# A change to a kernel

A Trainium2 kernel in raw Bass. Each change is traced through the code before it is run; then its result is given, and at the end why.

## The inputs

From the reference program:

~~~python
D_MODEL = 1024
BATCH = 1
SEQ = 128
DEPTH = 2
DEC_BATCH = 1
DEC_SEQ = 512
PAST_LEN = 128
GRID_W = 64
HEAD_DIM = 64
N_HEADS_A = 8
N_KV_HEADS = 2
Q_PER_KV = N_HEADS_A // N_KV_HEADS
N_HEADS_R = 8
D_ATTN = N_HEADS_A * HEAD_DIM
D_KV = N_KV_HEADS * HEAD_DIM
D_RWKV = N_HEADS_R * HEAD_DIM
WINDOW = 128
BLOCK = 128
ROPE_BASE = 10000.0
DECAY_RANK = 64
ICLR_RANK = 64
GATE_RANK = 128
CONV_W = 3
DECAY_SCALE = 0.606531
GN_EPS = 64e-5
N_KEYS = 128
N_EXPERTS = N_KEYS * N_KEYS
PEER_HEADS = 8
PEER_TOPK = 16
D_QUERY = 256
HALF_Q = D_QUERY // 2
PEER_CHUNK = 128
N_MOD = 6
EPS = 1e-6
NEG_INF = -1e30
D_IN = D_ATTN + 2 * D_KV + 3 * D_RWKV + 2 * DECAY_RANK + 2 * ICLR_RANK + GATE_RANK
kernel_name = "hybrid_dit_swa_rwkv7_peer_step"
~~~

The reference program's inputs, by name, type and shape:

~~~text
x_prompt: float32 [1, 128, 1024]
x_sample: float32 [1, 512, 1024]
cache_k: float32 [1, 2, 128, 2, 64]
cache_v: float32 [1, 2, 128, 2, 64]
state_rwkv: float32 [1, 2, 2, 8, 64, 64]
c: float32 [1, 1024]
c_ctx: float32 [1024]
w_mod: float32 [2, 1024, 6144]
b_mod: float32 [2, 6144]
norm1: float32 [2, 1024]
norm2: float32 [2, 1024]
w_in: float32 [2, 1024, 2688]
q_norm: float32 [2, 64]
k_norm: float32 [2, 64]
sink: float32 [2, 8]
conv_rkv: float32 [2, 3, 1536]
w0: float32 [2, 2, 512]
w2: float32 [2, 2, 64, 512]
a0: float32 [2, 2, 512]
a2: float32 [2, 2, 64, 512]
g2: float32 [2, 128, 512]
k_k: float32 [2, 512]
k_a: float32 [2, 512]
r_k: float32 [2, 8, 64]
ln_x_g: float32 [2, 512]
ln_x_b: float32 [2, 512]
w_out: float32 [2, 1024, 1024]
w_query: float32 [2, 1024, 2048]
sub_keys: float32 [2, 2, 128, 128]
expert_u: float32 [2, 16384, 1024]
expert_v: float32 [2, 16384, 1024]
~~~

## The kernel

This version passes the check below. Parts that the changes do not touch are left out, as marked.

~~~python
from contextlib import ExitStack, contextmanager
import numpy as np
import concourse.bass as bass
from concourse import mybir
F32 = mybir.dt.float32
F32R = mybir.dt.float32r
BF16 = mybir.dt.bfloat16
U32 = mybir.dt.uint32
ALU = mybir.AluOpType
ACT = mybir.ActivationFunctionType
AX = mybir.AxisListType
P = 128
D = 1024
KB = D // P
CTX, LAT = 128, 512
T = CTX + LAT
TILES = T // P
HALF = T // 2
LAYERS = 2
HD = 64
HEADS = 8
D_R = 512
RB = D_R // P
IN_BLOCKS = 21
Q_BLOCKS = 16
OUT_BLOCKS = 8
W_BLOCKS = IN_BLOCKS + OUT_BLOCKS + Q_BLOCKS
Z_K, Z_V, Z_RKV, Z_WD, Z_AD, Z_GD = 4, 5, 6, 18, 19, 20
# ... lines 29 to 31 left out
GN_EPS = 64e-5
DECAY = 0.606531
CHUNK = 64
CHUNKS = T // CHUNK
# ... lines 36 to 38 left out
FIRST_SEM = 110
SEGMENTS = ((0, 0, CTX), (1, CTX, T))
# ... lines 41 to 49 left out
def stage(nc, *names):
    sems = [nc.alloc_semaphore(n, num=FIRST_SEM + i) for i, n in enumerate(names)]
    with nc.Block(name="stage_" + names[0], no_gpsimd_drain=True) as block:
        yield (block, *sems)
    nc.all_engine_barrier(sems_to_clear=range(FIRST_SEM, FIRST_SEM + len(sems)))
    for sem in sems:
        nc.release_semaphore(sem)
class Names:
    pass
class Chain:
    def __init__(self, eng, sem, base=0):
        self.eng, self.sem, self.base, self.n = eng, sem, base, 0
# ... lines 62 to 65 left out
    def mark(self, ins):
        self.n += 1
        ins.then_inc(self.sem, 1)
        return self.base + self.n
# ... lines 70 to 80 left out
            def _(sp):
                for dst, src in ((s.x, s.d["x_in"]), (cond, s.d["cond"]), (s.ones, s.d["ones"]), (s.blk, s.d["blk"]),
                                 (s.ident, s.d["ident"])):
                    sp.dma_start(dst[:], src).then_inc(loaded, 16)
                sp.wait_ge(loaded, 80)
            @block.scalar
            def _(act):
                act.wait_ge(loaded, 80)
                nc.scalar.activation(tanh_c[:], cond[:], ACT.Tanh, scale=0.5).then_inc(tanhed, 1)
            @block.vector
            def _(dve):
                link = Chain(dve, chain)
                dve.wait_ge(loaded, 80)
                dve.wait_ge(tanhed, 1)
                link(nc.vector.tensor_scalar(tanh_c[:], tanh_c[:], 0.5, 0.5, ALU.mult, ALU.add))
                link(nc.vector.tensor_tensor(cond[:], cond[:], tanh_c[:], ALU.mult))
                link(nc.vector.tensor_copy(s.silu_parts[:, :, 0:2], cond[:]))
                nc.vector.tensor_tensor(s.silu_parts[:, :, 2:4], cond[:], s.silu_parts[:, :, 0:2].bitcast(F32),
                                        ALU.subtract)
def modulation(nc, s, layer):
    CH = 4
    N = 48 // CH
    W = CH * P
    U = 3
    with ExitStack() as mem:
        w = mem.enter_context(nc.sbuf_tensor("mod_w", [P, U, KB, W], F32))
        w_hi = mem.enter_context(nc.sbuf_tensor("mod_w_hi", [P, U, KB, W], F32R))
        w_lo = mem.enter_context(nc.sbuf_tensor("mod_w_lo", [P, U, KB, W], F32R))
        rows = mem.enter_context(nc.sbuf_tensor("mod_rows", [4, U, W], F32))
        ps = mem.enter_context(nc.psum_tensor("mod_ps", [4, U, W], F32))
        ps_t = mem.enter_context(nc.psum_tensor("mod_ps_t", [P, 48 * 4], F32))
        with stage(nc, "mod_pv", *["mod_w%d" % u for u in range(U)], "mod_hi", "mod_split", "mod_done", "mod_rows", "mod_turned",
# ... lines 113 to 115 left out
            def _(sp):
                sp.dma_start(s.pv[:], s.d["pv"][bass.ds(layer, 1)].rearrange("a p n -> p (a n)")).then_inc(pv_loaded, 16)
                with sp.Fori(0, N // U) as i:
                    for u in range(U):
                        sp.wait_ge(split, i * U + u + 1)
                        sp.dma_start(w[:, u], s.d["w_mod"][bass.ds(layer * N + i * U + u, 1)]
                                     .rearrange("a p k n -> p (a k) n")).then_inc(w_loaded[u], 16)
            @block.scalar
            def _(act):
                act.sem_inc(rows_ready, U)
                def high(n, turn, u):
                    act.wait_ge(w_loaded[u], turn * 16 + 16)
                    act.wait_ge(done, n + 1)
                    nc.scalar.activation(w_hi[:, u], w[:, u], ACT.Copy).then_inc(hi_ready, 1)
# ... lines 130 to 143 left out
            def _(pe):
                pe.sem_inc(done, U)
                pe.sem_inc(turned, U)
                def product(n, u):
# ... lines 148 to 187 left out
def rms_modulate(nc, s, name, gain, shift, hi, lo):
    with ExitStack() as mem:
        sq = mem.enter_context(nc.sbuf_tensor(name + "_sq", [P, 2, T], F32))
        r = mem.enter_context(nc.sbuf_tensor(name + "_r", [P, T], F32))
        h = mem.enter_context(nc.sbuf_tensor(name + "_h", [P, 3, T], F32))
        ps = mem.enter_context(nc.psum_tensor(name + "_ps", [P, 2, 512], F32))
# ... lines 194 to 208 left out
            def _(pe):
                for kb in range(KB):
                    pe.wait_ge(sq_ready, kb + 1)
                    for q in range(2):
                        last = nc.tensor.matmul(ps[:, q, 0:HALF], s.ones[:], sq[:, kb % 2, q * HALF:(q + 1) * HALF],
                                                start=(kb == 0), stop=(kb == KB - 1))
                    last.then_inc(summed, 1)
# ... lines 216 to 239 left out
def matmul_split(nc, out, w_hi, w_lo, hi, lo, first, last):
    terms = ((w_hi, hi), (w_hi, lo), (w_lo, hi))
    for n, (a, b) in enumerate(terms):
        for q in range(2):
            ins = nc.tensor.matmul(out[:, q, 0:HALF], a, b[:, q * HALF:(q + 1) * HALF],
                                   start=(first and n == 0), stop=(last and n == 2))
    return ins
def project(nc, s, name, layer, first_block, n_blocks, unroll, hi, lo, evacuate, scores=None):
    U = unroll
    with ExitStack() as mem:
        raw = mem.enter_context(nc.sbuf_tensor(name + "_raw", [P, U, KB, P], F32))
        w_hi = mem.enter_context(nc.sbuf_tensor(name + "_whi", [P, U, KB, P], F32R))
        w_lo = mem.enter_context(nc.sbuf_tensor(name + "_wlo", [P, U, KB, P], F32R))
        ps = mem.enter_context(nc.psum_tensor(name + "_ps", [P, U, 2, 512], F32))
# ... lines 254 to 258 left out
            def _(sp):
                with sp.Fori(0, n_blocks // U) as i:
                    for u in range(U):
                        sp.wait_ge(split, i * U + u + 1)
                        sp.dma_start(raw[:, u], s.d["w_blocks"][bass.ds(layer * W_BLOCKS + first_block + i * U + u, 1)]
                                     .rearrange("a p k n -> p (a k) n")).then_inc(loaded[u], 16)
# ... lines 265 to 317 left out
def mixer_input(nc, s, layer, hi, lo, cum):
    order = [Z_AD, Z_WD] + [Z_RKV + 4 + b for b in range(4)] + [Z_RKV + 8 + b for b in range(4)] + \
            [Z_RKV + b for b in range(4)] + [Z_K, 0, 1, 2, 3, Z_V, Z_GD]
    N = len(order)
    FIRST = {name: order.index(n) for name, n in (("k", Z_RKV + 4), ("v", Z_RKV + 8), ("r", Z_RKV), ("qk", Z_K))}
    z, rk = s.z, s.rkv
# ... lines 324 to 330 left out
    def column(name, n):
        return s.pvs(name)[:, n:n + 1]
    def halves(ap):
        return ap.rearrange("p (q n) -> p q n", q=2)
    with ExitStack() as mem:
        def sb(name, shape, dt=F32):
            return mem.enter_context(nc.sbuf_tensor("mi_" + name, shape, dt))
        raw = sb("raw", [P, 2, KB, P])
        w_hi, w_lo = sb("w_hi", [P, 2, KB, P], F32R), sb("w_lo", [P, 2, KB, P], F32R)
# ... lines 340 to 343 left out
        squares = (z[:, Z_WD, :], z[:, Z_AD, :], spare[:, 0:T], spare[:, T:2 * T], z[:, Z_GD, :])
        sel = sb("sel", [P, 52])
        root_k, root_q = z[0:8, Z_GD, :], z[0:10, Z_WD, :]
        wide_k, wide_q = z[0:10, Z_V, :], z[0:10, Z_AD, :]
        ps = mem.enter_context(nc.psum_tensor("mi_ps", [P, 2, 2, 512], F32))
        side = mem.enter_context(nc.psum_tensor("mi_side", [P, 2, 2, 512], F32))
# ... lines 350 to 353 left out
        with stage(nc, *["mi_" + n for n in names]) as (block, *sems):
            e = dict(zip(names, sems))
            w_in = (e["w_in0"], e["w_in1"])
            @block.sync
            def _(sp):
                def load(n):
                    sp.dma_start(raw[:, n % 2], s.d["w_blocks"][bass.ds(layer * W_BLOCKS + order[n], 1)]
                                 .rearrange("a p k n -> p (a k) n")).then_inc(w_in[n % 2], 16)
# ... lines 362 to 377 left out
            def _(pool):
                chunks = running.rearrange("p (c t) -> p c t", c=CHUNKS)
                nc.gpsimd.memset(chunks[:, :, 1:], 1.0)
                nc.gpsimd.memset(chunks[:, :, 0:1], 0.0).then_inc(e["running"], 1)
                nc.gpsimd.memset(cum[:, 0:4, :, 0:1], 0.0).then_inc(e["running"], 1)
                nc.gpsimd.memset(cum[:, 4:8, :, CHUNK:], 0.0).then_inc(e["running"], 1)
                pool.wait_ge(e["v_turned"], TILES)
                pool.wait_ge(e["bonus"], 4)
                nc.gpsimd.memset(value, 0.0)
            @block.tensor
            def _(pe):
                mm, tr = nc.tensor.matmul, nc.tensor.transpose
                def project_block(n):
# ... lines 391 to 413 left out
                def summed(squares, b, n):
# ... lines 415 to 490 left out
            def _(act):
                def high(n):
                    act.wait_ge(w_in[n % 2], n // 2 * 16 + 16)
                    if n >= 2:
                        act.wait_ge(e["done"], n - 1)
                    nc.scalar.activation(w_hi[:, n % 2], raw[:, n % 2], ACT.Copy).then_inc(e["hi"], 1)
                def evacuate(n):
# ... lines 498 to 510 left out
                def rates_a(b):
# ... lines 512 to 515 left out
                    for d in range(2):
                        act.wait_ge(e["rate_tanh"], 2 * b + d + 1)
                        nc.scalar.activation(kmod[d][:, b, :], kmod[d][:, b, :], ACT.Copy, bias=0.5,
                                             scale=0.5).then_inc(e["rate_a"], 1)
# ... lines 520 to 534 left out
                for n in range(N):
# ... lines 536 to 545 left out
                    if 4 <= n < 8:
                        b = n - 4
                        act.wait_ge(e["conv"], b + 1)
                        nc.scalar.activation(z[:, 10 + b, :], rk[:, 4 + b, :], ACT.Square,
                                             scale=column("k_k", b)).then_inc(e["kk_sq"], 1)
# ... lines 551 to 557 left out
                    if n in (13, 14):
                        d = n - 13
                        act.wait_ge(e["kka"], 4 * d + 4)
                        for b in range(4):
                            nc.scalar.activation(kmod[d][:, b, :], kmod[d][:, b, :], ACT.Identity, bias=one_ka[:, b:b + 1],
                                                 scale=column("k_a", b)).then_inc(e["kmod"], 1)
# ... lines 564 to 572 left out
            def _(dve):
                v, link = nc.vector, Chain(dve, e["chain"])
                def low(n):
                    dve.wait_ge(e["hi"], n + 1)
                    v.tensor_tensor(w_lo[:, n % 2], raw[:, n % 2], w_hi[:, n % 2].bitcast(F32),
                                    ALU.subtract).then_inc(e["low"], 1)
# ... lines 579 to 587 left out
                v.tensor_scalar(half0[:, 8:16], s.pvs("w0"), 0.5, None, ALU.mult).then_inc(e["small"], 1)
                low(0)
                low(1)
                for n in range(N):
# ... lines 592 to 596 left out
                    if order[n] in conv_out:
                        dve.wait_ge(e["chain"], at)
                        shifted(order[n], 2).then_inc(e["conv"], 1)
                    if 8 <= n < 12:
                        b = n - 8
                        dve.wait_ge(e["rate_c"], 2 * b + 2)
                        for d in range(2):
                            flat = cum[:, 4 * d + b].rearrange("p c t -> p (c t)")
                            flat = flat if d == 0 else flat[:, ::-1]
                            v.tensor_tensor_scan(flat, running, flat, 0.0, ALU.mult,
                                                 ALU.add).then_inc(e["scanned"], 1)
                    if n == 9:
                        dve.wait_ge(e["kk_summed"], 1)
                        v.tensor_scalar(halves(root_k), side[0:8, 0, :, 0:HALF], EPS, None, ALU.add).then_inc(e["kk_ms"], 1)
                        dve.wait_ge(e["kk_sqrt"], 1)
                        v.reciprocal(root_k, root_k).then_inc(e["kk_root"], 1)
                    if n in (10, 11):
                        for b in (2 * (n - 10), 2 * (n - 10) + 1):
                            dve.wait_ge(e["kk_wide"], b + 1)
                            v.scalar_tensor_tensor(halves(kk[:, b, :]), halves(rk[:, 4 + b, :]), column("k_k", b),
                                                   side[:, 1 - b % 2, :, 0:HALF], ALU.mult, ALU.mult).then_inc(e["kk"], 1)
# ... lines 618 to 628 left out
                                                   ALU.mult, ALU.mult).then_inc(e["y"], 1)
                    if n in (14, 15):
                        d = n - 14
                        dve.wait_ge(e["kmod"], 4 * d + 4)
                        at = link.mark(v.tensor_tensor(kmod[d], kmod[d], rk[:, 4:8, :], ALU.mult))
                    if 15 <= n < 19:
                        b = n - 15
                        if b == 0:
                            dve.wait_ge(e["chain"], at)
                        dve.wait_ge(e["y_summed"], b + 1)
                        v.tensor_tensor(halves(rk[:, 4 + b, :]), side[:, 1 - b % 2, :, 0:HALF], halves(value[:, b, :]),
                                        ALU.mult).then_inc(e["bonus"], 1)
                    if n == 19:
                        dve.wait_ge(e["qk_summed"], 1)
                        v.tensor_scalar(halves(root_q), side[0:10, 0, :, 0:HALF], sel[0:10, 50:51], sel[0:10, 51:52], ALU.mult,
                                        ALU.add).then_inc(e["qk_ms"], 1)
                        dve.wait_ge(e["qk_sqrt"], 1)
                        v.reciprocal(root_q, root_q).then_inc(e["qk_root"], 1)
                for b in range(5):
                    dve.wait_ge(e["qk_wide"], b + 1)
# ... lines 649 to 700 stand in the diff
            return mem.enter_context(nc.sbuf_tensor("at_" + name, shape, F32))
        rope = sb("rope", [P, 2, LAT])
        swap = sb("swap", [P, P])
        rot = sb("rot", [P, 5, LAT])
        k_tiles = sb("k_tiles", [P, 7, P])
        v_tiles = sb("v_tiles", [P, 7, P])
        ck = sb("ck", [P, P])
        cv = sb("cv", [P, P])
        with mem.enter_context(ExitStack()) as inner:
            ps = inner.enter_context(nc.psum_tensor("rope_ps", [P, 5, LAT], F32))
            ps_v = inner.enter_context(nc.psum_tensor("rope_psv", [P, 2, 4 * P], F32))
            with stage(nc, "rope_loaded", "rope_kv_out", "rope_rotated", "rope_v_ready", "rope_cos",
                       "rope_chain", "rope_v_taken") as \
                    (block, loaded, kv_out, rotated, v_ready, cos_done, chain, v_taken):
                @block.sync
                def _(sp):
                    for dst, src in ((rope, s.d["rope"]), (swap, s.d["swap"]),
                                     (ck, s.d["cache_k"][bass.ds(layer, 1)].rearrange("a p n -> p (a n)")),
                                     (cv, s.d["cache_v"][bass.ds(layer, 1)].rearrange("a p n -> p (a n)"))):
                        sp.dma_start(dst[:], src).then_inc(loaded, 16)
                    sp.dma_start(s.d["kv_out"][bass.ds(layer, 1)].rearrange("a p b n -> p (a b) n"),
                                 s.z[:, Z_K:Z_V + 1, 0:CTX]).then_inc(kv_out, 16)
                    sp.wait_ge(kv_out, 16)
                @block.tensor
                def _(pe):
                    pe.wait_ge(loaded, 64)
# ... lines 727 to 734 left out
                def _(pool):
                    pool.wait_ge(loaded, 64)
                    pool.wait_ge(rotated, 1)
                    nc.gpsimd.tensor_tensor(s.z[:, 3:5, CTX:T], s.z[:, 3:5, CTX:T], bcast(rope[:, 0], 1, 2),
                                            ALU.mult).then_inc(cos_done, 1)
                @block.scalar
                def _(act):
                    act.wait_ge(v_ready, 1)
                    nc.scalar.activation(v_tiles[:, 0, :], ps_v[:, 0, 0:P], ACT.Copy).then_inc(v_taken, 1)
                    nc.scalar.activation(v_tiles[:, 2:5, :].rearrange("p a n -> p (a n)"), ps_v[:, 0, P:4 * P],
                                         ACT.Copy).then_inc(v_taken, 1)
                    nc.scalar.activation(v_tiles[:, 5, :], ps_v[:, 1, 0:P], ACT.Copy).then_inc(v_taken, 1)
# ... lines 747 to 775 left out
        with nc.Fori(0, TILES) as m:
            with stage(nc, "at_mask", "at_staged", "at_scores", "at_masked", "at_top", "at_exp",
# ... lines 778 to 781 left out
                def _(sp):
                    sp.dma_start(mask[:], s.d["masks"][bass.ds(m, 1)].rearrange("a p n -> p (a n)")).then_inc(mask_in, 16)
                def half(n):
                    return slice((n % 2) * HD, (n % 2) * HD + HD)
# ... lines 786 to 859 left out
def rwkv_stream(nc, s, w, d):
# ... lines 861 to 866 left out
    st.cum = w.cum[:, 4 * d:4 * d + 4]
    def channels(ap):
        return ap.rearrange("p (b t) -> p b t", t=P)
    def blocks(ap):
        return ap.rearrange("p (j t) -> p j t", t=CHUNK)
    home = w.home[d]
    W = home["W"].rearrange("p (n b t) -> p n b t", n=3, t=P)
# ... lines 874 to 885 left out
    st.ps = w.ps[:, 4 * d:4 * d + 4, :]
# ... lines 887 to 894 left out
def rwkv_scan(nc, s, w, layer):
# ... lines 896 to 901 left out
    with stage(nc, *["r%d_%s" % (d, n) for d in range(2) for n in names]) as (block, *sems):
# ... lines 903 to 918 left out
        def _(act):
# ... lines 920 to 928 left out
            def tokens(st, i, n, dst, bank, sign):
                act.wait_ge(st.e["tr_done"], 3 * i + n)
                nc.scalar.activation(dst.rearrange("p (h b) k -> p h b k", h=2),
                                     st.ps[:, bank, :].rearrange("p (b h k) -> p h b k", h=2, k=CHUNK), ACT.Copy,
                                     scale=sign).then_inc(st.e["tr_taken"], 1)
# ... lines 934 to 968 left out
        def _(pool):
# ... lines 970 to 979 left out
            def rk(st, i, n):
# ... lines 981 to 1096 left out
                        v.tensor_tensor(st.state[1 - n], st.ps[:, 1, 0:256], st.sum, ALU.add).then_inc(st.e["chain"], 1)
# ... lines 1098 to 1114 left out
        def _(pe):
            mm, tr = nc.tensor.matmul, nc.tensor.transpose
# ... lines 1117 to 1146 left out
            for i in range(TILES):
# ... lines 1148 to 1216 left out
                for n in range(2):
                    for st in streams:
# ... lines 1219 to 1227 left out
                        else:
                            pe.wait_ge(e["chain"], 1)
# ... lines 1230 to 1242 left out
def rwkv(nc, s, layer, cum):
    with ExitStack() as work:
        def wb(name, *shape):
            return work.enter_context(nc.sbuf_tensor("rw_" + name, [P, *shape], F32))
        w = Names()
        w.cum = cum
        w.masks, w.ident2 = wb("masks", 2, 10, 64), wb("ident2", 64)
        flat = "p b t -> p (b t)"
        bonus = s.rkv[:, 4:8, :].rearrange(flat)
        kv, rates = s.z[:, 4:6, :].rearrange(flat), s.z[:, 18:20, :].rearrange(flat)
        w.home = [{}, {}]
        for d in range(2):
            h = w.home[d]
            for n, name in enumerate(("nb", "GT")):
                h[name] = bonus[:, (2 * d + n) * D_R:(2 * d + n + 1) * D_R]
            h["kt"] = kv[:, d * D_R:(d + 1) * D_R]
            h["state"] = rates[:, d * D_R:(d + 1) * D_R]
            h["init"] = (bonus[:, 4 * D_R:4 * D_R + 256], bonus[:, 4 * D_R + 256:5 * D_R])[d]
            for name in ("aT", "bT", "kT", "rT", "FT", "LT", "PT0", "PT1", "M", "MT", "X", "a_tok", "q1"):
                h[name] = wb("%s%d" % (name, d), D_R)[:]
            h["W"] = wb("W%d" % d, 3 * D_R)[:]
            h["WC"] = wb("WC%d" % d, 16)[:]
        w.ps = work.enter_context(nc.psum_tensor("rw_ps", [P, 8, 512], F32))
        with stage(nc, "rw_loaded") as (block, loaded):
            @block.sync
            def _(sp):
                for dst, src in ((w.masks, s.d["r_masks"]), (w.ident2, s.d["ident2"])):
# ... lines 1270 to 1366 stand in the diff
        keys = mem.enter_context(nc.sbuf_tensor("sub_keys", [P, 2, N_KEYS], F32))
        sc = mem.enter_context(nc.sbuf_tensor("sc", [P, TILES, N_KEYS], F32))
        val = mem.enter_context(nc.sbuf_tensor("sc_val", [P, TILES, TOPK], F32))
        idx = mem.enter_context(nc.sbuf_tensor("sc_idx", [P, TILES, TOPK], U32))
        idle = mem.enter_context(nc.sbuf_tensor("sc_idle", [P, 1], F32))
        ps = mem.enter_context(nc.psum_tensor("score_ps", [P, 2, 8, N_KEYS], F32))
        s.x_away = nc.alloc_semaphore("x_away", num=FIRST_SEM - 2)
        with stage(nc, "keys_loaded") as (block, loaded):
            @block.sync
            def _(sp):
                sp.dma_start(s.d["x_spill"], s.x[:]).then_inc(s.x_away, 16)
                sp.dma_start(keys[:], s.d["sub_keys"][bass.ds(layer, 1)].rearrange("a p c n -> p (a c) n")).then_inc(loaded, 16)
                sp.wait_ge(loaded, 16)
        def evacuate(act, i, u, block_ps, sc_done, sc_taken, chain):
            act.wait_ge(sc_done, i * 2 + u + 1)
            return nc.scalar.activation(q[:, u].rearrange("p (q n) -> p q n", q=2), block_ps[:, :, 0:HALF], ACT.Copy)
        def multiply(pe, i, taken, sc_done, sc_taken, chain):
            for u in range(2):
                pe.wait_ge(taken, i * 2 + 2 + u + 1)
# ... lines 1386 to 1392 left out
            def link(ins=None):
                if ins is not None:
                    counted(ins)
                v.memset(idle[:], 0.0)
# ... lines 1397 to 1419 left out
def experts(nc, s, layer, norm, query):
    H, K = HEADS, TOPK
    B, S, N = 4, 2, 16
    LEAD, ROWS, LAST_ROWS = 6, 3, 2
    CHUNKS = P // N
# ... lines 1425 to 1428 left out
    G = 4
# ... lines 1430 to 1432 left out
    with ExitStack() as mem:
        def sb(name, shape, dt=F32):
            return mem.enter_context(nc.sbuf_tensor("tk_" + name, shape, dt))
        hi, lo = sb("h2_hi", [P, KB, T], F32R), sb("h2_lo", [P, KB, T], F32R)
# ... lines 1437 to 1456 left out
    with ExitStack() as mem:
        def sb(name, shape, dt=F32):
            return mem.enter_context(nc.sbuf_tensor("ex_" + name, shape, dt))
# ... lines 1460 to 1469 left out
    with ExitStack() as mem:
        ps = mem.enter_context(nc.psum_tensor("ex_ps", [P, 8, 512], F32))
# ... lines 1472 to 1479 left out
        with stage(nc, *["ex_" + n for n in names]) as (block, *sems):
# ... lines 1481 to 1486 left out
            def _(sp):
                def load(r):
                    if r < N_KEYS:
                        if r >= 4:
                            sp.wait_ge(e["u_split"], r - 3)
                        sp.dma_start(u_raw[:, r % 4], s.d["expert_u"][bass.ds(layer * N_KEYS + r, 1)]
                                     .rearrange("a p k n -> p (a k) n")).then_inc(u_in[r % 4], 16)
# ... lines 1494 to 1627 left out
            def _(act):
                def high(base, turns, at):
                    act.wait_ge(u_in[at % 4], turns * (TURN // 4 * 16) + (at // 4 + 1) * 16)
                    if at >= 2:
                        act.wait_ge(e["a_done"], base + (at - 1))
                    nc.scalar.activation(u_hi[:, at % 2], u_raw[:, at % 4], ACT.Copy).then_inc(e["u_hi"], 1)
# ... lines 1634 to 1643 left out
                def widen(m, n):
                    act.wait_ge(e["hot"], m * CHUNKS + (n // B + 1))
                    act.wait_ge(e["grid_ps"], m * (P // B) + (n + 1))
                    nc.scalar.activation(on_j[:, n % S], tokens_of(n // B % 2, 1, n % B), ACT.Copy).then_inc(e["onj"], 1)
                def take(m, n):
                    half, at = n // (P // B // 2), n % (P // B // 2)
# ... lines 1650 to 1733 left out
            def _(pool):
                def low(base, at):
                    pool.wait_ge(e["u_hi"], base + (at + 1))
                    nc.gpsimd.tensor_tensor(u_lo[:, at % 2], u_raw[:, at % 4], u_hi[:, at % 2].bitcast(F32),
                                            ALU.subtract).then_inc(e["u_split"], 1)
# ... lines 1739 to 1782 left out
            def _(dve):
# ... lines 1784 to 1859 left out
                def low_wa(i, h, k):
                    dve.wait_ge(e["wa_hi"], i * G + (k + 1))
                    v.tensor_tensor(wa_lo[h][:, k], wa[:, k % 2], wa_hi[h][:, k].bitcast(F32),
                                    ALU.subtract).then_inc(e["wa_split"], 1)
                def add_y(i, b):
# ... lines 1865 to 1868 left out
                    else:
                        v.tensor_tensor(yb, yb, new, ALU.add).then_inc(e["y_added"], 1)
# ... lines 1871 to 1901 left out
                for b in range(KB):
# ... lines 1903 to 1906 left out
                    for c, at, z in SEGMENTS:
                        v.scalar_tensor_tensor(s.x[:, b, at:z], y[:, b, at:z], s.mod[:, 5 * KB + b, c:c + 1],
                                               s.x[:, b, at:z], ALU.mult, ALU.add)
    nc.all_engine_barrier(sems_to_clear=range(FIRST_SEM - 2, FIRST_SEM - 1))
    nc.release_semaphore(s.x_away)
def build(nc, d):
    with ExitStack() as mem:
        def sb(name, *shape):
            return mem.enter_context(nc.sbuf_tensor(name, [P, *shape], F32))
        s = Names()
        s.d = d
        s.x = sb("x", KB, T)
        s.ones, s.blk, s.ident = sb("ones", P), sb("blk", P), sb("ident", P)
        s.silu_parts = mem.enter_context(nc.sbuf_tensor("silu_parts", [P, KB, 4], F32R))
        s.mod, s.gain1, s.gain2 = sb("mod", 48, 2), sb("gain1", KB, 2), sb("gain2", KB, 2)
        s.pv = sb("pv", NPV)
        s.pvs = lambda n: s.pv[:, PV[n][0]:PV[n][1]]
        load_constants(nc, s)
        with nc.Fori(0, LAYERS) as layer:
            modulation(nc, s, layer)
            with ExitStack() as mixers:
# ... lines 1928 to 1943 stand in the diff
            @block.sync
            def _(sp):
                sp.dma_start(d["x_out"], s.x[:]).then_inc(stored, 16)
                sp.wait_ge(stored, 16)
def rope_tables():
    quarter = HD // 4
    freqs = (10000.0 ** (-np.arange(quarter, dtype=np.float32) / np.float32(quarter))).astype(np.float32)
    tok = np.arange(LAT)
    table = np.zeros((HD, 2, LAT), np.float32)
    swap = np.zeros((HD, HD), np.float32)
    for f in range(HD):
        part, i = f // (2 * quarter), f % (2 * quarter)
        pos = (tok // 64 if part == 0 else tok % 64).astype(np.float32)
        ang = pos * freqs[i % quarter]
        table[f, 0], table[f, 1] = np.cos(ang), np.sin(ang)
        if i < quarter:
            swap[f + quarter, f] = -1.0
        else:
            swap[f - quarter, f] = 1.0
# ... lines 1963 to 1978 left out
        before = (a < b) if d == 0 else (a > b)
# ... lines 1980 to 1989 left out
    return np.tile(masks.transpose(2, 0, 1, 3), (2, 1, 1, 1)), np.tile(np.eye(CHUNK, dtype=np.float32), (2, 1))
def layout(x):
# ... lines 1992 to 1995 left out
    def blocks(w, width=P):
# ... lines 1997 to 1999 left out
    w_in = x["w_in"][:, :, np.r_[pairs, 512:x["w_in"].shape[2]]]
# ... lines 2001 to 2026 left out
    sel, wide = np.zeros((P, 52), np.float32), np.zeros((10, 5 * P), np.float32)
# ... lines 2028 to 2038 left out
def kernel(**inputs):
# ... lines 2040 to 2043 left out
    dram = {name: nc.dram_tensor("in_" + name, a.shape, mybir.dt.from_np(a.dtype), kind="ExternalInput").ap()
            for name, a in arrays.items()}
    for name, shape in OUTS.items():
        dram[name] = nc.dram_tensor("out_" + name, shape, F32, kind="ExternalOutput").ap()
    dram["grid"] = nc.dram_tensor("grid_scratch", (2 * TILES, P, N_KEYS, P // 2), F32, kind="Internal").ap()
    dram["act_spill"] = nc.dram_tensor("act_spill", (N_KEYS, P, T), F32, kind="Internal").ap()
    dram["x_spill"] = nc.dram_tensor("x_spill", (P, KB, T), F32, kind="Internal").ap()
    dram["bonus_spill"] = nc.dram_tensor("bonus_spill", (P, RB, T), F32, kind="Internal").ap()
# ... lines 2052 to 2059 left out
~~~

## The check

Each version is built for the chip and then run in the instruction-level simulator with its race detector on. The run must end, and the outputs must be finite and agree with the reference within bounds. A version can fail by a data race, a semaphore race, a deadlock, NaN or inf, wrong values, a read of memory that it has not written, or a refusal by the build. The simulator fills memory that was never written with NaN and refuses most reads of bytes that still belong to an earlier tile.

## Change 1, to the kernel above

~~~diff
--- before.py
+++ after.py
@@ -649,52 +649,6 @@
                     block_z = halves(z[:, qk[b], :])
                     v.scalar_tensor_tensor(block_z, block_z, s.pvs("k_norm" if b == 0 else "q_norm"),
                                            side[:, 1 - b % 2, :, 0:HALF], ALU.mult, ALU.mult).then_inc(e["qk"], 1)
-def head_norm(nc, s, name, blocks, n_blocks, piece, mean_scale, eps, finish):
-    cols = n_blocks * T
-    pieces = cols // piece
-    G = 4
-    GP = pieces // G
-    with ExitStack() as mem:
-        sq = mem.enter_context(nc.sbuf_tensor(name + "_sq", [P, cols], F32))
-        ps = mem.enter_context(nc.psum_tensor(name + "_ps", [P, pieces, 512], F32))
-        with stage(nc, name + "_sq_ready", name + "_summed", name + "_ms", name + "_root", name + "_chain") as \
-                (block, sq_ready, summed, ms_ready, root, chain):
-            def part(ap, g):
-                return ap[:, g * GP * piece:(g + 1) * GP * piece]
-            @block.scalar
-            def _(act):
-                for g in range(G):
-                    nc.scalar.activation(part(sq, g), part(blocks, g), ACT.Square).then_inc(sq_ready, 1)
-                for g in range(G):
-                    act.wait_ge(ms_ready, g + 1)
-                    nc.scalar.activation(part(sq, g), part(sq, g), ACT.Sqrt).then_inc(root, 1)
-            @block.tensor
-            def _(pe):
-                for n in range(pieces):
-                    if n % GP == 0:
-                        pe.wait_ge(sq_ready, n // GP + 1)
-                    last = nc.tensor.matmul(ps[:, n, 0:piece], s.blk[:], sq[:, n * piece:(n + 1) * piece],
-                                            start=True, stop=True)
-                    if n % GP == GP - 1:
-                        last.then_inc(summed, 1)
-            @block.vector
-            def _(dve):
-                link = Chain(dve, chain)
-                for g in range(G):
-                    dve.wait_ge(summed, g + 1)
-                    nc.vector.tensor_scalar(part(sq, g).rearrange("p (n c) -> p n c", n=GP),
-                                            ps[:, g * GP:(g + 1) * GP, 0:piece], mean_scale, eps, ALU.mult,
-                                            ALU.add).then_inc(ms_ready, 1)
-                inverted = []
-                for g in range(G + 1):
-                    if g < G:
-                        dve.wait_ge(root, g + 1)
-                        inverted.append(link.mark(nc.vector.reciprocal(part(sq, g), part(sq, g))))
-                    if g >= 1:
-                        dve.wait_ge(chain, inverted[g - 1])
-                        last = nc.vector.tensor_tensor(part(blocks, g - 1), part(blocks, g - 1), part(sq, g - 1), ALU.mult)
-                link(last)
-                finish(dve, link)
 def attention(nc, s, layer):
     with ExitStack() as mem:
         def sb(name, shape):
@@ -1270,97 +1224,234 @@
                     sp.dma_start(dst[:], src).then_inc(loaded, 16)
                 sp.wait_ge(loaded, 32)
         rwkv_scan(nc, s, w, layer)
-    rwkv_finish(nc, s, layer)
-def rwkv_finish(nc, s, layer):
-    y, bonus = s.x[:, 4:8, :], s.rkv[:, 4:8, :]
-    def pieces(ap, n):
-        return ap[:, n // 2, (n % 2) * HALF:(n % 2 + 1) * HALF]
+def finish_mixer(nc, s, layer, hi, lo):
+    y, bonus, squares, product = s.x[:, 4:8, :], s.rkv[:, 4:8, :], s.mix[:, 0:4, :], s.mix[:, 4:8, :]
+    scaled, gate_g = s.z[:, 10:14, :], s.z[:, 14:18, :]
+    gd, g2, root, wide = s.z[:, Z_GD, :], s.z[:, 4, 0:D_R], s.z[0:8, 18, :], s.z[0:10, 19, :]
+    U = 4
+    def column(name, n):
+        return s.pvs(name)[:, n:n + 1]
+    def halves(ap):
+        return ap.rearrange("p (q n) -> p q n", q=2)
+    def half(ap, q):
+        return ap[:, q * HALF:(q + 1) * HALF]
     with ExitStack() as mem:
-        ps = mem.enter_context(nc.psum_tensor("mean_ps", [P, 8, 512], F32))
-        s.bonus_back, s.x_back = (nc.alloc_semaphore(n, num=FIRST_SEM - 2 + k) for k, n in enumerate(("bonus_back", "x_back")))
-        with stage(nc, "mean_done") as (block, done):
+        raw = mem.enter_context(nc.sbuf_tensor("fm_raw", [P, U, KB, P], F32))
+        w_hi = mem.enter_context(nc.sbuf_tensor("fm_w_hi", [P, U, KB, P], F32R))
+        w_lo = mem.enter_context(nc.sbuf_tensor("fm_w_lo", [P, U, KB, P], F32R))
+        sel = mem.enter_context(nc.sbuf_tensor("fm_sel", [P, 52], F32))
+        ps = mem.enter_context(nc.psum_tensor("fm_ps", [P, 2, 2, 512], F32))
+        side = mem.enter_context(nc.psum_tensor("fm_side", [P, 2, 2, 512], F32))
+        names = ["w_in0", "w_in1", "w_in2", "w_in3", "g2_in", "sel_in", "bonus_in", "x_low_in", "x_high_in", "tanh", "sig",
+                 "attn_hi", "attn_lo_v", "attn_lo_p", "w_hi", "w_lo", "mean", "centred", "sq", "summed", "ms", "sqrt", "root",
+                 "gate", "gate_g", "gated_bonus", "scaled", "wide", "normed", "mixed", "mixed_hi", "mixed_lo", "done", "added"]
+        with stage(nc, *["fm_" + n for n in names]) as (block, *sems):
+            e = dict(zip(names, sems))
+            w_in = [e["w_in%d" % u] for u in range(U)]
             @block.sync
             def _(sp):
-                sp.dma_start(bonus, s.d["bonus_spill"]).then_inc(s.bonus_back, 16)
+                def load(n):
+                    sp.dma_start(raw[:, n % U], s.d["w_blocks"][bass.ds(layer * W_BLOCKS + IN_BLOCKS + n, 1)]
+                                 .rearrange("a p k n -> p (a k) n")).then_inc(w_in[n % U], 16)
+                load(0)
+                sp.dma_start(g2, s.d["g2"][bass.ds(layer, 1)].rearrange("a p n -> p (a n)")).then_inc(e["g2_in"], 16)
+                sp.dma_start(sel[:], s.d["sel"]).then_inc(e["sel_in"], 16)
+                sp.dma_start(wide, s.d["wide"]).then_inc(e["sel_in"], 16)
+                load(1)
+                sp.dma_start(bonus, s.d["bonus_spill"]).then_inc(e["bonus_in"], 16)
+                load(2)
+                load(3)
+                sp.dma_start(s.x[:, 0:4, :], s.d["x_spill"][:, 0:4, :]).then_inc(e["x_low_in"], 16)
+                sp.wait_ge(e["scaled"], RB)
+                sp.dma_start(y, s.d["x_spill"][:, 4:8, :]).then_inc(e["x_high_in"], 16)
+                for n in range(U, OUT_BLOCKS):
+                    sp.wait_ge(e["w_lo"], n - U + 1)
+                    load(n)
             @block.tensor
             def _(pe):
-                for n in range(8):
-                    last = nc.tensor.matmul(ps[:, n, 0:HALF], s.blk[:], pieces(y, n), start=True, stop=True)
-                last.then_inc(done, 1)
+                mm = nc.tensor.matmul
+                def mean(b):
+                    if b >= 2:
+                        pe.wait_ge(e["centred"], b - 1)
+                    for q in range(2):
+                        last = mm(side[:, b % 2, q, 0:HALF], s.blk[:], half(y[:, b, :], q), start=True, stop=True)
+                    last.then_inc(e["mean"], 1)
+                def gate(b):
+                    if b == 0:
+                        pe.wait_ge(e["g2_in"], 16)
+                        pe.wait_ge(e["sig"], 1)
+                    if b < 2:
+                        pe.wait_ge(e["centred"], b + 3)
+                    else:
+                        pe.wait_ge(e["gate_g"], b - 1)
+                        pe.wait_ge(e["gated_bonus"], b - 1)
+                    for q in range(2):
+                        last = mm(side[:, b % 2, q, 0:HALF], g2[:, b * P:(b + 1) * P], half(gd, q), start=True, stop=True)
+                    last.then_inc(e["gate"], 1)
+                def sums():
+                    pe.wait_ge(e["sel_in"], 32)
+                    for b in range(RB):
+                        pe.wait_ge(e["sq"], b + 1)
+                        for q in range(2):
+                            last = mm(ps[0:8, 1, q, 0:HALF], sel[:, 10 * b:10 * b + 8], half(squares[:, b, :], q),
+                                      start=(b == 0), stop=(b == RB - 1))
+                    last.then_inc(e["summed"], 1)
+                def widen(b):
+                    if b < 2:
+                        pe.wait_ge(e["gate_g"], b + 3)
+                        pe.wait_ge(e["gated_bonus"], b + 3)
+                    else:
+                        pe.wait_ge(e["normed"], 2 * b - 2)
+                    for q in range(2):
+                        pe.wait_ge(e["root"], q + 1)
+                        mm(side[:, b % 2, q, 0:HALF], wide[0:8, b * P:(b + 1) * P], half(root, q), start=True,
+                           stop=True).then_inc(e["wide"], 1)
+                def project_block(n, blocks):
+                    u = n % 2
+                    if blocks[0] == 0:
+                        pe.wait_ge(e["w_lo"], n + 1)
+                        if n == 1:
+                            pe.wait_ge(e["ms"], 2)
+                        if n >= 2:
+                            pe.wait_ge(e["added"], n - 1)
+                    for kb in blocks:
+                        if n < 2:
+                            if kb < 2:
+                                pe.wait_ge(e["attn_lo_v"], kb + 1)
+                            elif kb < 4:
+                                pe.wait_ge(e["attn_lo_p"], kb - 1)
+                            else:
+                                pe.wait_ge(e["mixed_lo"], kb - 3)
+                        last = matmul_split(nc, ps[:, u], w_hi[:, n % U, kb], w_lo[:, n % U, kb], hi[:, kb], lo[:, kb],
+                                            kb == 0, kb == KB - 1)
+                    if blocks[-1] == KB - 1:
+                        last.then_inc(e["done"], 1)
+                for b in range(RB):
+                    mean(b)
+                gate(0)
+                gate(1)
+                sums()
+                gate(2)
+                gate(3)
+                project_block(0, range(0, 4))
+                widen(0)
+                widen(1)
+                project_block(1, range(0, 4))
+                widen(2)
+                widen(3)
+                for kb in range(4, KB):
+                    project_block(0, range(kb, kb + 1))
+                    project_block(1, range(kb, kb + 1))
+                for n in range(2, OUT_BLOCKS):
+                    project_block(n, range(KB))
+            @block.scalar
+            def _(act):
+                def weight_high(n):
+                    act.wait_ge(w_in[n % U], n // U * 16 + 16)
+                    if n >= U:
+                        act.wait_ge(e["done"], n - U + 1)
+                    nc.scalar.activation(w_hi[:, n % U], raw[:, n % U], ACT.Copy).then_inc(e["w_hi"], 1)
+                def square(b):
+                    act.wait_ge(e["centred"], b + 1)
+                    nc.scalar.activation(squares[:, b, :], y[:, b, :], ACT.Square).then_inc(e["sq"], 1)
+                def take_gate(b):
+                    act.wait_ge(e["gate"], b + 1)
+                    nc.scalar.activation(halves(gate_g[:, b, :]), side[:, b % 2, :, 0:HALF], ACT.Copy,
+                                         scale=column("ln_g", b)).then_inc(e["gate_g"], 1)
+                def high(b):
+                    act.wait_ge(e["mixed"], b + 1)
+                    nc.scalar.activation(hi[:, 4 + b], product[:, b, :], ACT.Copy).then_inc(e["mixed_hi"], 1)
+                nc.scalar.activation(gd, gd, ACT.Tanh, scale=0.5).then_inc(e["tanh"], 1)
+                for b in range(RB):
+                    nc.scalar.activation(hi[:, b], s.z[:, b, :], ACT.Copy).then_inc(e["attn_hi"], 1)
+                weight_high(0)
+                for b in range(RB):
+                    square(b)
+                take_gate(0)
+                take_gate(1)
+                weight_high(1)
+                for q in range(2):
+                    act.wait_ge(e["ms"], q + 1)
+                    nc.scalar.activation(half(root, q), half(root, q), ACT.Sqrt).then_inc(e["sqrt"], 1)
+                take_gate(2)
+                take_gate(3)
+                weight_high(2)
+                weight_high(3)
+                for b in range(RB):
+                    high(b)
+                for n in range(U, OUT_BLOCKS):
+                    weight_high(n)
+            @block.gpsimd
+            def _(pool):
+                def weight_low(n):
+                    pool.wait_ge(e["w_hi"], n + 1)
+                    nc.gpsimd.tensor_tensor(w_lo[:, n % U], raw[:, n % U], w_hi[:, n % U].bitcast(F32),
+                                            ALU.subtract).then_inc(e["w_lo"], 1)
+                for b in (2, 3):
+                    pool.wait_ge(e["attn_hi"], b + 1)
+                    nc.gpsimd.tensor_tensor(lo[:, b], s.z[:, b, :], hi[:, b].bitcast(F32),
+                                            ALU.subtract).then_inc(e["attn_lo_p"], 1)
+                weight_low(0)
+                for b in range(RB):
+                    pool.wait_ge(e["gate_g"], b + 1)
+                    pool.wait_ge(e["centred"], b + 1)
+                    nc.gpsimd.tensor_tensor(scaled[:, b, :], y[:, b, :], gate_g[:, b, :], ALU.mult).then_inc(e["scaled"], 1)
+                    if b == 1:
+                        weight_low(1)
+                for n in range(2, OUT_BLOCKS):
+                    weight_low(n)
             @block.vector
             def _(dve):
-                dve.wait_ge(done, 1)
-                yq = y.rearrange("p b (q n) -> p (b q) n", q=2)
-                nc.vector.scalar_tensor_tensor(yq, ps[:, :, 0:HALF], -1.0 / HD, yq, ALU.mult, ALU.add)
-    def affine(dve, link):
-        for b in range(RB):
-            last = nc.vector.tensor_scalar(y[:, b, :], y[:, b, :], s.pvs("ln_g")[:, b:b + 1],
-                                           s.pvs("ln_b")[:, b:b + 1], ALU.mult, ALU.add)
-        link(last)
-        dve.wait_ge(s.bonus_back, 16)
-        link(nc.vector.tensor_tensor(y, y, bonus, ALU.add))
-    head_norm(nc, s, "gn", y.rearrange("p b t -> p (b t)"), 4, HALF, 1.0 / HD, GN_EPS, affine)
-    with ExitStack() as mem:
-        g2 = mem.enter_context(nc.sbuf_tensor("gate_w", [P, D_R], F32))
-        ps = mem.enter_context(nc.psum_tensor("gate_ps", [P, 8, 512], F32))
-        with stage(nc, "gate_loaded", "gate_tanh", "gate_ready", "gate_done", "gate_mixed") as \
-                (block, loaded, tanhed, ready, done, mixed):
-            gd = s.z[:, Z_GD, :]
-            @block.sync
-            def _(sp):
-                sp.dma_start(g2[:], s.d["g2"][bass.ds(layer, 1)].rearrange("a p n -> p (a n)")).then_inc(loaded, 16)
-                sp.wait_ge(mixed, 1)
-                sp.dma_start(s.x[:], s.d["x_spill"]).then_inc(s.x_back, 16)
-            @block.scalar
-            def _(act):
-                nc.scalar.activation(gd, gd, ACT.Tanh, scale=0.5).then_inc(tanhed, 1)
-            @block.tensor
-            def _(pe):
-                pe.wait_ge(loaded, 16)
-                pe.wait_ge(ready, 1)
-                for n in range(8):
-                    last = nc.tensor.matmul(ps[:, n, 0:HALF], g2[:, (n // 2) * P:(n // 2 + 1) * P],
-                                            gd[:, (n % 2) * HALF:(n % 2 + 1) * HALF], start=True, stop=True)
-                last.then_inc(done, 1)
-            @block.vector
-            def _(dve):
-                dve.wait_ge(tanhed, 1)
-                nc.vector.tensor_scalar(gd, gd, 0.5, 0.5, ALU.mult, ALU.add).then_inc(ready, 1)
-                dve.wait_ge(done, 1)
-                nc.vector.tensor_tensor(s.mix[:, 4:8, :].rearrange("p b (q n) -> p (b q) n", q=2),
-                                        ps[:, :, 0:HALF], y.rearrange("p b (q n) -> p (b q) n", q=2),
-                                        ALU.mult).then_inc(mixed, 1)
-def split_mix(nc, s, hi, lo):
-    def mixed(b):
-        return s.z[:, b] if b < 4 else s.mix[:, b]
-    with stage(nc, "mix_hi") as (block, hi_ready):
-        @block.scalar
-        def _(act):
-            for b in range(KB):
-                nc.scalar.activation(hi[:, b], mixed(b), ACT.Copy).then_inc(hi_ready, 1)
-        @block.vector
-        def _(dve):
-            for b in range(KB):
-                dve.wait_ge(hi_ready, b + 1)
-                nc.vector.tensor_tensor(lo[:, b], mixed(b), hi[:, b].bitcast(F32), ALU.subtract)
-def output_projection(nc, s, layer, hi, lo):
-    def evacuate(act, i, u, ps):
-        return nc.scalar.activation(s.mix[:, bass.ds(i * 2 + u, 1), :].rearrange("p a (q n) -> p (a q) n", q=2),
-                                    ps[:, :, 0:HALF], ACT.Copy)
-    project(nc, s, "out", layer, IN_BLOCKS, OUT_BLOCKS, 2, hi, lo, evacuate)
-    add_gated(nc, s, "mixed", s.mix, 2 * KB)
-    nc.all_engine_barrier(sems_to_clear=range(FIRST_SEM - 2, FIRST_SEM))
-    for sem in (s.bonus_back, s.x_back):
-        nc.release_semaphore(sem)
-def add_gated(nc, s, name, y, gate):
-    with stage(nc, name + "_chain") as (block, chain):
-        @block.vector
-        def _(dve):
-            dve.wait_ge(s.x_back, 16)
-            for b in range(KB):
-                for c, lo, hi in SEGMENTS:
-                    nc.vector.scalar_tensor_tensor(s.x[:, b, lo:hi], y[:, b, lo:hi], s.mod[:, gate + b, c:c + 1],
-                                                   s.x[:, b, lo:hi], ALU.mult, ALU.add)
+                v = nc.vector
+                def low(b):
+                    dve.wait_ge(e["mixed_hi"], b + 1)
+                    v.tensor_tensor(lo[:, 4 + b], product[:, b, :], hi[:, 4 + b].bitcast(F32),
+                                    ALU.subtract).then_inc(e["mixed_lo"], 1)
+                dve.wait_ge(e["tanh"], 1)
+                v.tensor_scalar(gd, gd, 0.5, 0.5, ALU.mult, ALU.add).then_inc(e["sig"], 1)
+                for b in range(RB):
+                    dve.wait_ge(e["mean"], b + 1)
+                    v.scalar_tensor_tensor(halves(y[:, b, :]), side[:, b % 2, :, 0:HALF], -1.0 / HD, halves(y[:, b, :]),
+                                           ALU.mult, ALU.add).then_inc(e["centred"], 1)
+                    if b < 2:
+                        dve.wait_ge(e["attn_hi"], b + 1)
+                        v.tensor_tensor(lo[:, b], s.z[:, b, :], hi[:, b].bitcast(F32),
+                                        ALU.subtract).then_inc(e["attn_lo_v"], 1)
+                def gated_bonus(b):
+                    dve.wait_ge(e["gate"], b + 1)
+                    dve.wait_ge(e["bonus_in"], 16)
+                    v.scalar_tensor_tensor(halves(bonus[:, b, :]), halves(bonus[:, b, :]), column("ln_b", b),
+                                           side[:, b % 2, :, 0:HALF], ALU.add, ALU.mult).then_inc(e["gated_bonus"], 1)
+                gated_bonus(0)
+                gated_bonus(1)
+                dve.wait_ge(e["summed"], 1)
+                for q in range(2):
+                    v.tensor_scalar(half(root, q), ps[0:8, 1, q, 0:HALF], 1.0 / HD, GN_EPS, ALU.mult,
+                                    ALU.add).then_inc(e["ms"], 1)
+                gated_bonus(2)
+                gated_bonus(3)
+                for q in range(2):
+                    dve.wait_ge(e["sqrt"], q + 1)
+                    v.reciprocal(half(root, q), half(root, q)).then_inc(e["root"], 1)
+                for b in range(RB):
+                    dve.wait_ge(e["scaled"], b + 1)
+                    for q in range(2):
+                        dve.wait_ge(e["wide"], 2 * b + q + 1)
+                        v.tensor_tensor(half(product[:, b, :], q), half(scaled[:, b, :], q), side[:, b % 2, q, 0:HALF],
+                                        ALU.mult).then_inc(e["normed"], 1)
+                    if b >= 1:
+                        low(b - 1)
+                    dve.wait_ge(e["normed"], 2 * b + 2)
+                    dve.wait_ge(e["gated_bonus"], b + 1)
+                    v.tensor_tensor(product[:, b, :], product[:, b, :], bonus[:, b, :], ALU.add).then_inc(e["mixed"], 1)
+                low(RB - 1)
+                for n in range(OUT_BLOCKS):
+                    dve.wait_ge(e["done"], n + 1)
+                    dve.wait_ge(e["x_low_in" if n < 4 else "x_high_in"], 16)
+                    for c, q, a, b in ((0, 0, 0, CTX), (1, 0, CTX, HALF), (1, 1, HALF, T)):
+                        last = v.scalar_tensor_tensor(s.x[:, n, a:b], ps[:, n % 2, q, a - q * HALF:b - q * HALF],
+                                                      s.mod[:, 2 * KB + n, c:c + 1], s.x[:, n, a:b], ALU.mult, ALU.add)
+                    last.then_inc(e["added"], 1)
 def query_scores(nc, s, layer, hi, lo, best, best_f):
     with ExitStack() as mem:
         q = mem.enter_context(nc.sbuf_tensor("q_block", [P, 2, T], F32))
@@ -1928,16 +2019,15 @@
                 s.z = mixers.enter_context(nc.sbuf_tensor("z", [P, IN_BLOCKS, T], F32))
                 s.mix = mixers.enter_context(nc.sbuf_tensor("mix", [P, KB, T], F32))
                 s.v_tok = s.z[:, Z_RKV:Z_RKV + 4, :].rearrange("p b t -> p (b t)").rearrange("p (m n) -> p m n", n=D_R)
-                with nc.sbuf_tensor("rk", [P, KB, T], F32) as s.rkv, \
-                        nc.sbuf_tensor("cum", [P, KB, CHUNKS, CHUNK + 1], F32) as cum:
+                s.rkv = mixers.enter_context(nc.sbuf_tensor("rk", [P, KB, T], F32))
+                with nc.sbuf_tensor("cum", [P, KB, CHUNKS, CHUNK + 1], F32) as cum:
                     with nc.sbuf_tensor("h1_hi", [P, KB, T], F32R) as hi, nc.sbuf_tensor("h1_lo", [P, KB, T], F32R) as lo:
                         rms_modulate(nc, s, "n1", s.gain1, 0, hi, lo)
                         mixer_input(nc, s, layer, hi, lo, cum)
                     attention(nc, s, layer)
                     rwkv(nc, s, layer, cum)
                 with nc.sbuf_tensor("m_hi", [P, KB, T], F32R) as hi, nc.sbuf_tensor("m_lo", [P, KB, T], F32R) as lo:
-                    split_mix(nc, s, hi, lo)
-                    output_projection(nc, s, layer, hi, lo)
+                    finish_mixer(nc, s, layer, hi, lo)
             experts(nc, s, layer, lambda hi, lo: rms_modulate(nc, s, "n2", s.gain2, 3 * KB, hi, lo),
                     lambda *to: query_scores(nc, s, layer, *to))
         with stage(nc, "x_stored") as (block, stored):
~~~

### Trace

1. The diff, hunk by hunk.
 - `head_norm` is removed, with its own PSUM tensor, stage and chain.
 - `rwkv_finish`, `split_mix`, `output_projection` and `add_gated` are removed, with `bonus_back` and `x_back` at `FIRST_SEM - 2` and `- 1`.
 - `finish_mixer` is added: one stage with 34 semaphores, SBUF `raw`, `w_hi`, `w_lo`, `sel`, PSUM `ps` and `side` (4 banks each), and reuse of z blocks 4, 10-20, `mix`, `s.x` and `rkv`.
 - `build` keeps `rk` alive through the finish and calls `finish_mixer`.

2. Space. Is `rk` one buffer too many?
 - Before the finish tensors: x 20480, three constants 1536, silu 128, mod 384, gains 128, z 53760, mix 20480, rk 20480, giving 117376 bytes plus pv.
 - `hi` and `lo` add 40960, the weights 3*16384 = 49152, `sel` 208, giving 207696 plus pv.
 - The passing `rwkv` holds 117376 + cum 20800 + masks 5120 + ident2 256 + 26*2048 + 12288 + 128 = 209216 plus the same pv. The new peak is lower, so it fits. PSUM is exactly 8 banks.

3. Semaphores. The 34 names take numbers 110 to 143, and the end barrier clears that range. `x_away` at 108 is allocated later and no longer has a neighbour to clash with. Every DMA count is waited for: `w_in` by ACT, `g2_in` and `sel_in` (32, both transfers) by PE, `bonus_in`, `x_low_in` and `x_high_in` by DVE. No DMA outlives the stage.

4. Weight ring, U = 4.
 - `load(4)` waits `w_lo >= 1`. That increment follows `w_hi >= 1`, so both readers of raw slot 0 are finished.
 - `weight_high(4)` waits `w_in0 >= 32` and `done >= 1`, meaning block 0. Pool's `weight_low(4)` waits `w_hi >= 5`, so it inherits `done`. For n = 7: `w_lo >= 4`, `w_in3 >= 32`, `done >= 4`. The second `w_in` increment starts only after the first 16 was consumed, so there is no mixed count.

5. The `side` banks.
 - `mean(2)` waits `centred >= 1`, `mean(3)` waits 2. `gate(0)` waits `centred >= 3`, the read of mean 2 in slot 0; `gate(1)` waits 4.
 - `gate(2)` waits `gate_g >= 1` and `gated_bonus >= 1`, both readers of gate 0; `gate(3)` waits 2.
 - `widen(0)` waits both at 3, `widen(1)` at 4. `widen(2)` waits `normed >= 2`, both halves of product 0; `widen(3)` waits 4. The q halves are separate banks, so DVE may read q = 0 while PE writes q = 1.

6. Do ACT and DVE meet in a bank? `take_gate(b)` waits `gate >= b + 1` and reads `side[:, b % 2, :, 0:HALF]`. `gated_bonus(b)` waits `gate >= b + 1` and `bonus_in >= 16` and reads the same region. Nothing orders the two. The Trainium skill's PSUM page states that a ScalarE read with a VectorE read on one bank and quadrant raises a collision on silicon. As memory accesses they are two reads and change no bytes. Whether the simulator's detector reports read against read is not shown by any printed line. ACT often reaches `take_gate(0)` after its squares while DVE waits for the bonus load, but that is timing only. This remains open.

7. The `ps` banks. `sums` writes `ps[0:8, 1, q]`, while block 0 uses `ps[:, 0]`. Block 1 waits `ms >= 2` before its start matmul. Blocks 0 and 1 interleave for kb 4 to 7 but sit in different banks, so one start flag cannot clear the other's bits. Block 2 waits `added >= 1`, block 7 waits 6, the last read of block 5 in the same slot.

8. Deadlock walk.
 - PE: means, gates 0 and 1, sums (four `sq`), gates 2 and 3, block 0 first half, widen 0 and 1, block 1 first half, widen 2 and 3, second halves.
 - ACT: squares need only `centred`. `take_gate(0)` and `(1)` precede `sqrt`. `ms` comes from DVE after `gated_bonus(1)` and `summed`. `take_gate(2)` needs `gate(2)`, which needs counts of 1 only.
 - DVE: `gated_bonus(3)` precedes the reciprocals, and `widen(0)` needs 3, which is met.
 - Pool: `weight_low(1)` needs `w_hi >= 2`, issued before `sqrt`. Block 1's first half needs `w_lo >= 2`, so `widen(2)` is reached.
 - SP: holds at `scaled >= 4`, which needs `gate_g` 4. `load(4)` then precedes block 4. `weight_high(4)` comes after `high(3)`, and PE needs only `mixed_lo` 4 for `done` 1. No cycle.

9. Reload of y. SP waits `scaled >= 4`. Other readers: the squares are covered because gate 3 follows `sums`, which waited `sq >= 4`; the means are covered by `centred`. x blocks 0 to 3 are no source for this stage, and DVE waits `x_low_in` before using them.

10. Same-engine dependencies on DVE. The skill warns that DRAIN does not make a read-after-write safe. The add on `product` waits `normed >= 2b + 2` and `gated_bonus >= b + 1`; reciprocals wait `sqrt`, which followed `ms`; the root is read by PE after `root`; `low(b)` waits `mixed_hi`, which followed `mixed`. The final updates of `s.x` touch disjoint columns.

11. Values. The old result was ((y - mean) * rstd * ln_g + ln_b + bonus) * gate. The new one is (centred * gate * ln_g) * rstd + (bonus + ln_b) * gate, the same. The final ranges 0:128, 128:320, 320:640 match `SEGMENTS` and the two banks. The builder of `sel` and `wide` is left out; `mixer_input` uses them for 8-row and 10-row sums with `EPS` added directly, consistent with unit selectors and a head order where blocks 0 to 3 give rows 0 to 7.

12. Overlays and legality. g2 in z 4, root in z 18, wide in z 19, scaled in 10-13 and gate_g in 14-17 do not meet attention output 0-3 or gd 20. `root` rows 0:8 are written before the matmul, and `wide[0:8]` is loaded. Pool touches SBUF only. Each DVE instruction has one PSUM input. ACT `Copy` takes a column scale, and the skill allows a per-partition scale operand.

13. Weighing. Ring, bank reuse, reload, deadlock and algebra all close. The riskiest new access is the paired read of `side` by `take_gate` and `gated_bonus`; PE's overwrite is closed by its two waits before `gate(2)`, but read against read is unordered. No write is involved, so the forecast is a pass, with a bank conflict as the main alternative.

Verdict before the run: it passes the check (chance of passing: 77 in 100).

### Result

The version failed with a data race.

~~~text
PsumBankConflict: PSUM bank conflict (core 0): DVE READ(fm_side) and the earlier Activation READ(fm_side) both use PSUM bank 4, partitions 0-31, and nothing orders them: the earlier instruction is Activation instruction #407 and engine DVE is only synchronized with Activation instructions through #399.
Prior Instruction I-10066 : ACT Activation wait:S[fm_gate]>=1 out=[dt.float32@z_set+8960:[[13440, 128], [1, 640]]] in=[dt.float32@fm_side_set:[[2048, 128], [512, 2], [1, 320]], 0, dt.float32@pv_set+74:[[146, 128], [1, 1]], 0] func=ActivationFunctionType.Copy  update:S[fm_gate_g]++1
Current Instruction I-10155 : DVE TensorScalarPtr wait:S[fm_bonus_in]>=16 out=[dt.float32@rk_set+2560:[[5120, 128], [1, 640]]] in=[dt.float32@rk_set+2560:[[5120, 128], [1, 640]], dt.float32@pv_set+78:[[146, 128], [1, 1]], dt.float32@fm_side_set:[[2048, 128], [512, 2], [1, 320]]] op0=AluOpType.add reverse0=False op1=AluOpType.mult reverse1=False apply_transpose=False is_tensor_scalar_addr=False is_scalar_tensor_tensor=True is_tensor_tensor_scan=False negate_second_output=False  update:S[fm_gated_bonus]++1
~~~

## Trying a fix

Step 6 found this fault. Activation #407 is `take_gate(0)`; DVE I-10155 is `gated_bonus(0)`. Both read `fm_side` bank 4, with DVE synchronized only through Activation #399. `gated_bonus(b)` must wait for `gate_g >= b + 1`; its body serves all four blocks.

~~~diff
--- before.py
+++ after.py
@@ -1420,4 +1420,5 @@
                 def gated_bonus(b):
                     dve.wait_ge(e["gate"], b + 1)
+                    dve.wait_ge(e["gate_g"], b + 1)
                     dve.wait_ge(e["bonus_in"], 16)
                     v.scalar_tensor_tensor(halves(bonus[:, b, :]), halves(bonus[:, b, :]), column("ln_b", b),
~~~

Each DVE gate read now follows the ACT read of the same slot. The new edge could close a cycle, but `take_gate(0)` and `take_gate(1)` need no DVE work beyond centring, and `take_gate(2)` and `take_gate(3)` need only `ms`, `gated_bonus` 1 and 2, all issued earlier. No space or increment changes. The remaining risk is a hidden later fault, such as the left-out contents of `sel` and `wide`; a pass is likely. Chance of passing: 88 in 100.

The patched version passed the check.

The pass bears out that ordering the two gate readers removes the conflict; the patched version was not run on a chip. The patch cures the fault and gives up DVE's freedom to read before ACT. One phrase of the forecast is too strong: `take_gate(0)` and `take_gate(1)` do need DVE work "beyond centring", because `gate(0)` waits for `sig`. DVE issues that before its means, so no cycle follows.

## Why change 1 failed

The deciding rule comes from the message and from the Trainium skill's PSUM page: two engines may not be in one bank and quadrant at once, reads against reads included. A wait that both share on TensorE orders each after the product and leaves them free to overlap.

Before the change VectorE alone read `gate_ps`, so no second reader had to be ordered. On a chip, reads that overlap raise `PSUM_COLLISION` and mostly return wrong data.

The trace in hindsight. Step 6 found the exact pair and wrote "Nothing orders the two". It then left the point open because no printed line shows how the detector treats read against read, and added that they "change no bytes". Step 13 turned that into a pass with "No write is involved".

The answer was available before the run. The PSUM page, which step 6 itself cites, includes ScalarE read with VectorE read. The hazard belongs to the bank, so unchanged bytes do not excuse it.

Steps 5 and 8 hold. Step 5 covers PE's overwrite against each reader, which says nothing about the two readers against each other. The walk in step 8 still closes in the patched version. Step 11 is loose on one point that does not bear on the failure: `mixer_input` adds `EPS` directly only to the 8-row sum, while the 10-row sum is scaled by `sel[0:10, 50:51]` and offset by `sel[0:10, 51:52]`. Step 12 should say at most one PSUM input: the reciprocals, `low` and the add on `product` have none.

To carry over. When a change lets two engines access one PSUM bank and quadrant, whether they read or write and even at different columns, look for waits, direct or through other engines, that order the two accesses. Here that means the two readers against each other as well as each reader against TensorE's next write.
